# A change to a kernel

A Trainium2 kernel in raw Bass. Each change is traced through the code before it is run; then its result is given, and at the end why.

## The inputs

From the reference program:

~~~python
D_MODEL = 1024
BATCH = 1
SEQ = 256
DEPTH = 2
MEM_LEN = 256
D_FF = 2816
LN_EPS = 1e-5
RMS_EPS = 1e-6
ROPE_THETA = 10000.0
DEEPNORM_ALPHA = (2 * DEPTH) ** 0.25
DEEPNORM_BETA = (8 * DEPTH) ** -0.25
Q_BLOCK = 128
NEG_INF = -1e30
N_BRANCHES = 4
GMLP_CHUNK = 128
GMLP_GROUPS = 4
GMLP_WIDTH = 512
GMLP_GROUP_DIM = GMLP_WIDTH // GMLP_GROUPS
CONV_WIDTH = 512
CONV_K = 3
MLA_HEADS = 8
MLA_Q_RANK = 256
MLA_KV_RANK = 128
MLA_NOPE = 64
MLA_ROPE = 32
MLA_V = 64
NSA_HEADS = 8
NSA_KV_GROUPS = 2
NSA_HPG = NSA_HEADS // NSA_KV_GROUPS
NSA_DIM = 64
NSA_KV_WIDTH = NSA_KV_GROUPS * NSA_DIM
CMP_BLOCK = 32
CMP_STRIDE = 16
SLC_BLOCK = 64
SLC_TOPK = 8
WINDOW = 512
XATTN_HEADS = 4
XATTN_DIM = 128
IN_SPLITS = (GMLP_WIDTH, GMLP_WIDTH,
             CONV_WIDTH, CONV_WIDTH, CONV_WIDTH,
             MLA_Q_RANK, MLA_KV_RANK, MLA_ROPE,
             NSA_HEADS * NSA_DIM) + (NSA_KV_WIDTH,) * 6 + (NSA_HEADS * 3,) + (D_MODEL,) * N_BRANCHES
IN_WIDTH = sum(IN_SPLITS)
def setup_inputs(seed=0):
    out = dict(first_inputs(seed))
    for name, value in second_inputs(seed + 1).items():
        if name != "x":
            out[name + "_2"] = value
    return out
def setup_inputs(seed=0):
    import zlib
    import numpy as np
    out = dict(_drawn_inputs(seed))
    spreads = {}
    factors = {'b_in': 5.232,
     'gmlp_ln_g': 8.0,
     'gmlp_ln_b': 8.0,
     'gmlp_bs': 8.0,
     'mla_qnorm_g': 8.0,
     'mla_kvnorm_g': 8.0,
     'nsa_pe_k': 25.384,
     'nsa_pe_v': 8.0,
     'ple_norm_2': 14.339,
     'gla_gate_bias_2': 3.507,
     'gla_head_norm_2': 3.908,
     'lru_conv_b_2': 3.083,
     'lru_ba_2': 64.0,
     'lru_bx_2': 42.167,
     'hgrn_lb_logits_2': 8.0,
     'hgrn_head_norm_2': 2.842}
    for name, (base, spread) in spreads.items():
        noise = np.random.default_rng([zlib.crc32(name.encode()), seed]).standard_normal(out[name].shape)
        drawn = base * np.exp(spread * noise) if base else spread * noise
        out[name] = __import__('jax').numpy.asarray(drawn.astype(out[name].dtype))
    for name, factor in factors.items():
        out[name] = (out[name] * factor).astype(out[name].dtype)
    return out
~~~

## The kernel

This version passes the check below. Parts that the changes do not touch are left out, as marked.

~~~python
from contextlib import ExitStack
import numpy as np
import concourse.bass as bass
from concourse import mybir
P = 128
F32 = mybir.dt.float32
F32R = mybir.dt.float32r
BF16 = mybir.dt.bfloat16
ACT = mybir.ActivationFunctionType
ALU = mybir.AluOpType
AX = mybir.AxisListType
D = 1024
T = 256
DC = D // P
TT = T // P
FF = 2816
FC = FF // P
DEPTH = 2
ALPHA = float((2 * DEPTH) ** 0.25)
LN_EPS, RMS_EPS = 1e-5, 1e-6
# ... lines 21 to 23 left out
Z_CC, Z_CH, Z_CB, Z_U, Z_N = 18, 22, 26, 30, 34
Z_UP, UP_CHUNKS = 21, 14
Z_GATES = 4 * DC
# ... lines 27 to 29 left out
RING = 4
# ... lines 31 to 46 left out
def count_blocks():
    ffn = 3 * FC
    first = (2 * ffn + Z_N + 3 + Z_GATES + 4 * 4 + DC
# ... lines 50 to 117 left out
    after = (p[None] > p[:, None]) * NEG
# ... lines 119 to 128 left out
    def up(self, key, k=1):
        self.n[key] = self.n.get(key, 0) + k
        return self.value(key)
# ... lines 132 to 141 left out
def build_program(nc, stream, small, table, masks, mix_w, mix_b, wcmp, x_in, mem_in, p_in, out):
# ... lines 143 to 146 left out
    with ctx:
        def sb(name, shape, dt=F32):
            return ctx.enter_context(nc.sbuf_tensor(name, shape, dt))
        def sem(name):
            return ctx.enter_context(nc.semaphore(name))
# ... lines 152 to 154 left out
        X = sb("X", [P, DC, T])
        XHB = sb("XHB", [P, DC, T + 2], F32R)
        XLB = sb("XLB", [P, DC, T + 2], F32R)
        XH, XL = XHB[:, :, 0:T], XLB[:, :, 0:T]
        W8 = sb("W8", [P, DC, T])
# ... lines 160 to 162 left out
        BH = sb("BH", [P, DC, T], F32R)
        BL = sb("BL", [P, DC, T], F32R)
# ... lines 165 to 176 left out
        S2 = sb("S2", [P, 512])
        S3 = sb("S3", [P, 512])
        S4 = sb("S4", [P, 512])
        EPS = sb("EPS", [P, 4])
# ... lines 181 to 187 left out
        VCs = sb("VCs", [CMP, P])
        VCB = sb("VCB", [P, 4, P])
        c8 = sb("c8", [P, 6, 8])
        LB = sb("LB", [P, 3, DC])
        LC = sb("LC", [P, 5, 4])
        BB = sb("BB", [P, 2, 2])
        Y = ctx.enter_context(nc.psum_tensor("Y", [P, 4, 512], F32))
        R = ctx.enter_context(nc.psum_tensor("R", [P, RING, 512], F32))
        raw_landed = [sem(f"raw_landed{i}") for i in range(RAW)]
        hi_done, lo_done, block_begun = sem("hi_done"), sem("lo_done"), sem("block_begun")
# ... lines 198 to 204 stand in the diff
        lam_abs, gate_abs, gate_ln, cum_ready, cum_exp, k_decayed = (sem("lam_abs"), sem("gate_abs"), sem("gate_ln"),
                                                                     sem("cum_ready"), sem("cum_exp"), sem("k_decayed"))
        lconv_done, lconv_hi, lconv_split = sem("lconv_done"), sem("lconv_hi"), sem("lconv_split")
        lam_ready, lru_a, lru_var, lru_sqrt = sem("lam_ready"), sem("lru_a"), sem("lru_var"), sem("lru_sqrt")
        gelu_arg, gelu_tanh, tanh_done = sem("gelu_arg"), sem("gelu_tanh"), sem("tanh_done")
        f_bounded, f_logged, states_done = sem("f_bounded"), sem("f_logged"), sem("states_done")
        o_squared, o_rstd = sem("o_squared"), sem("o_rstd")
        outs_scaled, outs_hi, outs_split = sem("outs_scaled"), sem("outs_hi"), sem("outs_split")
        act_step, dve_step = sem("act_step"), sem("dve_step")
        dve_act, dve_pe, act_dve, act_pe = sem("dve_act"), sem("dve_pe"), sem("act_dve"), sem("act_pe")
        scores_ready, pt_ready, o_ready, o_taken, y_ready = (sem("scores_ready"), sem("pt_ready"), sem("o_ready"),
                                                             sem("o_taken"), sem("y_ready"))
        out_stored, pool_const = sem("out_stored"), sem("pool_const")
        aside_ready, aside_taken = sem("aside_ready"), [sem(f"aside_taken{i}") for i in range(4)]
        lat_sq, lat_rstd, lat_scaled, lat_hi, lat_split = (sem("lat_sq"), sem("lat_rstd"), sem("lat_scaled"), sem("lat_hi"),
                                                           sem("lat_split"))
        v_centred, v_sq, v_rstd, v_normed = (sem("v_centred"), sem("v_sq"), sem("v_rstd"), sem("v_normed"))
        cx_built, kc_copied, vc_copied, kc_roped, q_roped = (sem("cx_built"), sem("kc_copied"), sem("vc_copied"),
                                                             sem("kc_roped"), sem("q_roped"))
        place_built, q_up, kv_up, ws_masked = sem("place_built"), sem("q_up"), sem("kv_up"), sem("ws_masked")
        cs_shifted, cs_exp, cmp_done = sem("cs_shifted"), sem("cs_exp"), sem("cmp_done")
        conv_split, us_split = sem("conv_split"), sem("us_split")
# ... lines 227 to 229 left out
        def tab(name, rows=P):
            a, n = tabs[name]
            return TB[0:rows, a:a + n]
        ONES, IDF = tab("ones"), tab("ident")
        QM = Z[:, 0:8, :]
        VM = W8[:, 0:4, :].rearrange("p (a b) t -> p a (b t)", a=2)
        VT = W8[:, 4:8, :].rearrange("p (a b) t -> p a (b t)", a=2)
        KX = O[:, 0:2, :].rearrange("p a (l n) -> p (a l) n", n=CMP)
        VX = O[:, 2:4, :].rearrange("p a (l n) -> p (a l) n", n=CMP)
        KM = M
# ... lines 240 to 245 stand in the diff
        ROOTS_G = [(S2, S3), (flat(G[:, 0, 0:2, :]), flat(G[:, 0, 2:4, :]))]
        ROOTS_H = [(S2, S3), (flat(O[:, 0:2, :]), flat(O[:, 2:4, :]))]
        def mla_unit(h):
            return dict(q=QM[:, h, :], k=KM[:, h, :], v=lambda kt: VM[:, kt, h * 64:h * 64 + 64], row=64 * (h % 2), width=64,
                        c=h // 2, first=True, last=h % 2 == 1, opens=h % 2 == 0, gate=None, scale=96 ** -0.5, full=False)
        def nsa_unit(u):
            c, br, g = u // 4, u // 2 % 2, u % 2
            k = Z_KS if br == 0 else Z_KW
            s = slice(64 * g, 64 * g + 64)
            return dict(q=Z[s, Z_Q + c, :], k=Z[s, k, :], v=lambda kt: VSW[:, 2 * br + kt, s], row=64 * g, width=64, c=c,
                        first=False, last=u % 4 == 3, opens=u % 4 == 0, gate=3 * (4 * g + c) + 1 + br, scale=0.125, full=False)
        def cross_unit(h):
            return dict(q=Z[:, 4 + h, :], k=Z[:, h, :], v=lambda kt: Z[:, 8 + 2 * kt:10 + 2 * kt, :].rearrange(
                "p a t -> p (a t)")[:, h * P:h * P + P], row=0, width=P, c=h, first=True, last=True, opens=True, gate=None,
# ... lines 260 to 262 left out
        def _(sp):
            sp.dma_start(raw[:, 0, :], stream[0]).then_inc(raw_landed[0], 16)
            for h in range(2):
                sp.dma_start(X[:, 4 * h:4 * h + 4, :], x_in[:, 4 * h:4 * h + 4, :]).then_inc(x_landed[h], 16)
# ... lines 267 to 280 left out
        def _(pool):
            pool.memset(ZB[:, :], 0.0).then_inc(pool_const, 1)
            pool.memset(EPS[:, 0:1], LN_EPS).then_inc(pool_const, 1)
            pool.memset(EPS[:, 1:2], RMS_EPS).then_inc(pool_const, 1)
            pool.memset(EPS[:, 2:3], 1.0).then_inc(pool_const, 1)
            pool.memset(EPS[:, 3:4], 1e-19).then_inc(pool_const, 1)
# ... lines 287 to 299 left out
        def _(pe):
            t = Tally()
            t.n.update(block=0, chunk=0)
            def claim():
                m = t.n["chunk"]
                t.up("chunk")
                b = m % RING
                if m >= RING:
                    pe.wait_ge(bank_taken[b], t.value(("round", b)))
                t.up(("round", b))
                return R[:, b, :]
# ... lines 311 to 314 left out
            def three(o, w, hi, lo, start, stop, begins=False, end=None):
# ... lines 316 to 320 left out
                if end is not None:
                    i.then_inc(end, 1)
            def dense(hi, lo, k_tiles=DC, ready=None, width=T):
                s = weights()
                for j in range(8 // k_tiles):
                    o = claim()
                    for k in range(k_tiles):
                        if ready is not None and j == 0:
                            ready(k)
                        a = (j * k_tiles + k) * P
                        three(o[:, 0:width], (slice(None), s, slice(a, a + P)), hi[:, k, :], lo[:, k, :], k == 0,
                              k == k_tiles - 1, begins=j == 0 and k == 0, end=chunk_ready if k == k_tiles - 1 else None)
            def together(n, hi, lo, ready, width=T):
# ... lines 334 to 337 left out
                for k in range(DC):
                    ready(k)
                    for j, (s, o) in enumerate(zip(slots, outs)):
# ... lines 341 to 348 left out
                        if k == DC - 1:
                            i.then_inc(chunk_ready, 1)
            def tokens_major(hi, lo, per=2, tiles=DC, between=None):
                o = [claim(), claim()]
                for b in range(tiles // per):
                    s = weights()
                    for kk in range(per):
                        k = b * per + kk
                        for tt in range(TT):
# ... lines 358 to 365 left out
                            if last:
                                i.then_inc(chunk_ready, 1)
                    if between is not None:
                        between(b)
            def from_dve(k=1):
                pe.wait_ge(dve_pe, t.up(dve_pe, k))
            def from_act(k=1):
                pe.wait_ge(act_pe, t.up(act_pe, k))
            def taken(m):
                pe.wait_ge(bank_taken[m % RING], m // RING + 1)
            def split_ready(k):
                from_dve()
            def spare_of(stage, name):
# ... lines 379 to 381 left out
                return Y[:, n % 4, :]
            def copied_of(stage, name):
                n = aside_number(stage, name)
                pe.wait_ge(aside_taken[n % 4], n // 4 + 1)
            def need(s, k=1):
                pe.wait_ge(s, t.up(s, k))
            def piece_ready(k):
                if k % 2 == 0:
                    need(outs_split)
            def means(wait):
                o = claim()
# ... lines 393 to 428 stand in the diff
                        up_pair()
                        down(j)
                    t.leave(trips)
                up_pair()
                down(FC - 2)
                down(FC - 1, end=y_ready)
            def stats(n, wait):
                o = claim()
                for c in range(n[0]):
                    wait(c)
                    i = pe.matmul(o[:, 0:T], ONES, n[1](c), start=c == 0, stop=c == n[0] - 1, skip_group_check=True)
                i.then_inc(chunk_ready, 1)
            def norm(n, src, mean, wait=None, centring=None, scaling=None):
                if mean:
# ... lines 443 to 445 left out
                stats((n, lambda c: W8[:, c, :]), lambda c: from_act())
                if scaling is not None:
                    scaling()
            def scores(u, a):
                S = Y[:, u % 2, :]
                if a["full"]:
                    for tt in range(TT):
                        i = pe.matmul(S[:, tt * T:tt * T + T], a["q"][:, tt * P:tt * P + P], a["k"], start=True, stop=True,
                                      skip_group_check=True)
# ... lines 455 to 469 left out
            def values(u, a):
# ... lines 471 to 480 left out
                lo = 0 if a["full"] else P
# ... lines 482 to 493 left out
            def scores_pair(u, a, b):
# ... lines 495 to 499 left out
                for x, v in enumerate((a, b)):
                    pe.matmul(S[x][:, P:3 * P], v["q"][:, P:T], v["k"], start=False, stop=True,
                              skip_group_check=True).then_inc(scores_ready, 1)
# ... lines 503 to 538 left out
            def mixer(l):
                base = t.n["chunk"]
                def evicted(c):
                    m = z_chunk(base, c)
                    pe.wait_ge(bank_taken[m % RING], m // RING + 1)
                spare = lambda name: spare_of(l, name)
                copied = lambda name: copied_of(l, name)
                def sums(name, srcs):
# ... lines 547 to 576 left out
                def up():
                    pe.wait_ge(lat_split, l + 1)
                    for _ in range(2):
                        dense(BH, BL, k_tiles=2)
                    s = weights()
                    for j in range(4):
                        three(claim()[:, 0:T], (slice(None), s, slice(j * P, j * P + P)), BH[:, 2, :], BL[:, 2, :], True, True,
                              begins=j == 0, end=chunk_ready)
                    for tt in range(TT):
                        o, sl = claim(), (slice(None), s, slice(512, 1024))
                        h, lo = BH[:, 2, tt * P:tt * P + P], BL[:, 2, tt * P:tt * P + P]
                        pe.matmul(o, h, wh[sl], start=True, stop=False)
                        pe.matmul(o, lo, wh[sl], start=False, stop=False)
                        pe.matmul(o, h, wl[sl], start=False, stop=True).then_inc(chunk_ready, 1)
                    pe.wait_ge(place_built, l + 1)
                    o = spare("place")
                    pe.matmul(o[:, 0:T], tab("place", 64), S1[0:64, :], start=True, stop=True).then_inc(aside_ready, 1)
# ... lines 594 to 605 left out
                def token_mix():
# ... lines 607 to 609 left out
                    for g in range(4):
                        o = spare(f"mix{g}")
                        a = g * P
                        for tt in range(TT):
                            c = slice(tt * P, tt * P + P)
                            pe.matmul(o[:, c], ONES[0:1, :], BSR[:, a:a + P], start=True, stop=False, skip_group_check=True)
                            i = pe.matmul(o[:, c], VT[:, tt, g * P:g * P + P], WS[:, g, :], start=False, stop=True,
                                          skip_group_check=True)
# ... lines 618 to 683 left out
                first = t.n["chunk"]
# ... lines 685 to 687 left out
            def cross():
# ... lines 689 to 693 left out
                first = t.n["chunk"]
# ... lines 695 to 697 left out
            def gla():
# ... lines 699 to 701 left out
                def evicted(m):
                    pe.wait_ge(bank_taken[(base + m) % RING], (base + m) // RING + 1)
# ... lines 704 to 759 left out
                for j in range(2):
                    o = spare(f"ss{j}")
                    need(o_squared)
                    pe.matmul(o, ONES, flat(M[:, 2 * j:2 * j + 2, :]), start=True, stop=True).then_inc(aside_ready, 1)
                dense(XH, XL)
                first = t.n["chunk"]
# ... lines 766 to 769 left out
            def hgrn():
                base = t.n["chunk"]
                spare = lambda name: spare_of("hgrn", name)
                def evicted(m):
                    pe.wait_ge(bank_taken[(base + m) % RING], (base + m) // RING + 1)
# ... lines 775 to 784 left out
                def outer(j):
                    copied_of("hgrn", f"kt{j}")
                    kv = [spare(f"kv{j}a"), spare(f"kv{j}b")]
                    for m in range(2):
                        for h in range(2):
                            for r in range(2):
                                a, w, k = slice(64 * r, 64 * r + 64), (2 * m + h) * P, (2 * m + h) * P
                                v = (2 * j + h) * P
                                i = pe.matmul(kv[r][:, w:w + P], KT[a, j, k:k + P], V[a, m, v:v + P], start=True, stop=True,
                                              skip_group_check=True)
                                if m == 1 and h == 1:
                                    i.then_inc(aside_ready, 1)
                def read(j):
# ... lines 798 to 800 left out
                    for h in range(2):
                        for n in range(4):
                            a, w = (2 * n + h) * P, h * T + n * 64
                            i = pe.matmul(o[:, w:w + 64], S[:, a:a + P], Z[:, 2 * j + h, n * 64:n * 64 + 64], start=True, stop=True,
                                          skip_group_check=True)
                    i.then_inc(aside_ready, 1)
                def head_sums(j):
                    o = spare(f"ss{j}")
                    need(o_squared)
                    pe.matmul(o, ONES, PR[:, j % 2, :], start=True, stop=True).then_inc(aside_ready, 1)
# ... lines 811 to 848 left out
                for c in range(16):
                    dense(XH, XL)
                    aside(c)
                first = t.n["chunk"]
                together(3, BH, BL, piece_ready)
                for _ in range(DC - 3):
                    dense(BH, BL)
                return first
            pe.wait_ge(pool_const, 5)
            xs = lambda c: X[:, c, :]
            ffn("first")
            pe.wait_ge(small_landed, 48)
            from_act()
            for l in range(DEPTH):
                norm(DC, xs, True, lambda c: from_dve())
                first = mixer(l)
                from_dve()
                dense(BH, BL)
                def mem_keys():
                    dense(BH, BL)
                    dense(BH, BL)
                def mem_values():
                    dense(BH, BL)
# ... lines 872 to 880 stand in the diff
                ffn("rms")
                norm(DC, None, False)
                gla() if l == 0 else hgrn()
                ffn("rms")
                def project():
                    pe.wait_ge(p_split, l + 1)
                    for _ in range(2):
                        dense(BH[:, 2:4, :], BL[:, 2:4, :], k_tiles=2)
                norm(DC, None, False, scaling=project)
                together(2, XH, XL, split_ready)
                for c in range(DC - 2):
                    dense(XH, XL)
# ... lines 893 to 895 left out
        def _(act):
            t = Tally()
            t.n.update(hi=0, chunk=0, begun=1)
            def split_next():
                n = t.n["hi"]
# ... lines 901 to 905 left out
                t.up("hi")
                act.activation(wh[:, n % SPLIT, :], raw[:, n % RAW, :], ACT.Copy).then_inc(hi_done, 1)
            def step(i):
                i.then_inc(act_step, 1)
                act.wait_ge(act_step, t.up(act_step))
# ... lines 911 to 916 left out
            def from_dve(k=1):
                act.wait_ge(dve_act, t.up(dve_act, k))
            def chunk():
                m = t.n["chunk"]
                act.wait_ge(chunk_ready, t.up("chunk"))
                t.up(("round", m % RING))
                return m, R[:, m % RING, :]
            def skip(k):
                for _ in range(k):
                    m = t.n["chunk"]
                    t.up("chunk")
                    t.up(("round", m % RING))
            def take(i, m, wait=True):
                i.then_inc(bank_taken[m % RING], 1)
                if wait:
                    act.wait_ge(bank_taken[m % RING], t.value(("round", m % RING)))
# ... lines 933 to 938 left out
            def need(s, k=1):
                act.wait_ge(s, t.up(s, k))
            def roots(stage, j, buffers):
                o = ready_of(stage, f"ss{j}")
                v, y = buffers[j % 2]
                step(act.activation(v[:, 0:512], o, ACT.Ln, scale=1.0 / 128 if stage == "gla" else 1.0 / 512, bias=EPS[:, 1:2]))
                act.activation(y[:, 0:512], v[:, 0:512], ACT.Exp, scale=-0.5).then_inc(o_rstd, 1)
            def piece(c, gain):
                from_dve()
                give_dve(act.activation(XH[:, c, :], X[:, c, :], ACT.Identity, scale=gain(c)))
                if c % 2 == 1:
                    act.activation(flat(W8[:, c - 1:c + 1, :]), flat(X[:, c - 1:c + 1, :]), ACT.Square).then_inc(x_squared, 1)
            def pieces(gain, bias=None):
                act.preload_act_table_set("natural_log_exp_and_others")
                if bias is not None:
                    give_dve(act.activation(XHB[:, :, T:T + 2], bias.unsqueeze(2).to_broadcast([P, DC, 2]), ACT.Copy))
                for c in range(DC):
                    piece(c, gain)
            def last_splits(gain):
                for c in range(DC - 1):
                    split_next()
                    if c == 0:
                        act.preload_act_table_set("natural_log_exp_and_others")
                    for p in {1: (0,), 2: (1, 2), 3: (3,), 4: (4,), 5: (5,), 6: (6, 7)}.get(c, ()):
# ... lines 963 to 972 stand in the diff
                def gate(j):
                    e, a = EB[:, j % 2, :], M[:, 2 + j % 2, :]
                    if kind == "first":
                        m, o = chunk()
                        a = o[:, 0:T]
                        skip(1)
                    else:
                        from_dve()
                        skip(2)
                    if kind == "ln":
                        step(act.activation(a, a, ACT.Identity, bias=BB[:, j % 2, 0:1]))
                    give_dve(act.activation(e, a, ACT.Tanh, scale=0.5))
                def rounded(j):
                    from_dve()
                    give_dve(act.activation(HH[:, j % 2, :], HID[:, j % 2, :], ACT.Copy))
                def pair(j):
                    gate(j)
                    split_next()
# ... lines 991 to 996 stand in the diff
                    rounded(0)
                    split_next()
                    split_next()
                else:
                    split_next()
                    late_root(eps)
                    split_next()
                    gate(0)
                    rounded(0)
                per = {"hi": BODY, "chunk": 8, "begun": BODY, act_dve: 8, dve_act: 4 if kind == "first" else 8,
                       **{("round", b): 2 for b in range(RING)}, **{("raw", r): 32 for r in range(RAW)}}
                if kind == "ln":
                    per[act_step] = 4
                with act.Fori(0, (FC - 2) // 4) as it:
                    t.enter(it, per)
                    for j in range(4):
                        pair(j + 1)
                    t.leave((FC - 2) // 4)
                if late is not None:
                    late()
                pair(FC - 1)
            def rstd(n, scale, eps, width=T):
                m, o = chunk()
                step(act.activation(S2[:, 0:width], o[:, 0:width], ACT.Ln, scale=scale, bias=EPS[:, eps:eps + 1]))
                give_dve(act.activation(S3[:, 0:width], S2[:, 0:width], ACT.Exp, scale=-0.5))
# ... lines 1022 to 1040 left out
            def softmax(u, a):
# ... lines 1042 to 1044 left out
                for tt in range(TT):
                    i = act.activation(PR[:, b, cuts[tt]:cuts[tt + 1]], S[:, cuts[tt]:cuts[tt + 1]], ACT.Exp, scale=a["scale"],
                                       bias=nm[:, b, tt:tt + 1], accum_out=ls[:, b, tt:tt + 1])
# ... lines 1048 to 1070 left out
            def plain(dst, scale=1.0, wait=False):
                m, o = chunk()
                take(act.activation(dst, o[:, 0:T], ACT.Copy, scale=scale), m, wait)
            def mixer(l):
                def z(c):
                    split_next()
                    m, o = chunk()
                    take(act.activation(Z[:, c, :], o[:, 0:T], ACT.Identity, bias=col(f"b_in{l}", c)), m, wait=False)
                base = t.n["chunk"]
                def evicted(c):
                    m = z_chunk(base, c)
                    act.wait_ge(bank_taken[m % RING], m // RING + 1)
                ready = lambda name: ready_of(l, name)
                took = lambda i, name: took_of(i, l, name)
                def root(name, at, scale, eps, sem_):
                    o = ready(name)
                    step(act.activation(S2[:, at:at + T], o[:, 0:T], ACT.Ln, scale=scale, bias=EPS[:, eps:eps + 1]))
                    act.activation(S3[:, at:at + T], S2[:, at:at + T], ACT.Exp, scale=-0.5).then_inc(sem_, 1)
                def up():
                    for _ in range(3):
                        split_next()
                    skip(8)
                    for j in range(4):
                        m, o = chunk()
                        act.activation(KM[0:64, 2 * j, :], o[0:64, 0:T], ACT.Copy)
                        take(act.activation(KM[64:128, 2 * j + 1, :], o[64:128, 0:T], ACT.Copy), m, wait=False)
                    for tt in range(TT):
                        m, o = chunk()
                        take(act.activation(VM[:, tt, :], o, ACT.Copy), m, wait=False)
                    o = ready("place")
                    act.activation(KM[64:128, 0:8:2, :], o[64:128, 0:T].unsqueeze(1).to_broadcast([64, 4, T]),
                                   ACT.Copy).then_inc(kv_up, 1)
                    took(act.activation(KM[0:64, 1:8:2, :], o[0:64, 0:T].unsqueeze(1).to_broadcast([64, 4, T]), ACT.Copy), "place")
                def aside(c):
# ... lines 1105 to 1112 left out
                    if c == 7:
                        for j in range(3):
                            act.wait_ge(lat_scaled, 3 * l + j + 1)
                            act.activation(BH[:, j, :], W8[:, j, :], ACT.Copy).then_inc(lat_hi, 1)
# ... lines 1117 to 1149 left out
                def gate(b, c):
# ... lines 1151 to 1153 left out
                    take(act.activation(G[:, b % 2, c, :], o[:, 0:T], ACT.Tanh, scale=0.5, bias=NB_IN[:, j:j + 1]), m, wait=False)
# ... lines 1155 to 1185 left out
            def cross():
                for tt in range(TT):
                    m, o = chunk()
                    take(act.activation(Z[:, 8 + 2 * tt:10 + 2 * tt, :].rearrange("p a t -> p (a t)"), o, ACT.Copy), m, wait=False)
# ... lines 1190 to 1194 left out
                act.sem_inc(act_pe, 1)
# ... lines 1196 to 1200 left out
            def piece_hi(j, src):
                need(outs_scaled)
                act.activation(flat(BH[:, 2 * j:2 * j + 2, :]), src, ACT.Copy).then_inc(outs_hi, 1)
            def gla(after):
# ... lines 1205 to 1209 left out
                def twice(z, second, func, **how):
# ... lines 1211 to 1213 left out
                    take(act.activation(second, o[:, 0:T], func, **how), m, wait=False)
# ... lines 1215 to 1228 left out
                act.activation(LC[:, 3, :], LC[:, 3, :], ACT.Ln, bias=EPS[:, 2:3]).then_inc(gate_ln, 1)
# ... lines 1230 to 1234 left out
                act.activation(e, e, ACT.Ln, bias=EPS[:, 2:3]).then_inc(gate_ln, 1)
# ... lines 1236 to 1262 left out
                for tt in range(TT):
                    m, o = chunk()
                    take(act.activation(flat(Z[:, 26 + 2 * tt:28 + 2 * tt, :]), o, ACT.Copy), m, wait=False)
# ... lines 1266 to 1272 left out
                for j in range(2):
                    o = ready_of("gla", f"o{j}")
                    act.activation(flat(M[:, 2 * j:2 * j + 2, :]), o, ACT.Square).then_inc(o_squared, 1)
# ... lines 1276 to 1291 left out
            def hgrn(after):
                base = t.n["chunk"]
                def evicted(m):
                    act.wait_ge(bank_taken[(base + m) % RING], (base + m) // RING + 1)
                def silu_part(c):
# ... lines 1297 to 1300 left out
                    act.activation(W8[:, c % 8, :], o[:, 0:T], ACT.Tanh, scale=0.5).then_inc(tanh_done, 1)
                def logs(b):
                    need(f_bounded)
                    v = W8[:, 4 * b:4 * b + 4, :]
                    act.activation(v, v, ACT.Ln).then_inc(f_logged, 1)
# ... lines 1306 to 1314 left out
                def values(b):
                    for tt in range(TT):
                        m, o = chunk()
                        v = G[:, 1, :, :].rearrange("p (t b c) k -> p t b (c k)", t=2, b=2)[:, tt, b, :]
                        take(act.activation(v, o, ACT.Copy), m, wait=False)
# ... lines 1320 to 1350 left out
                for c in range(8):
                    split_next()
                    m, o = chunk()
                    take(act.activation(Z[:, 8 + c, :], o[:, 0:T], ACT.Tanh, scale=0.5), m, wait=False)
# ... lines 1355 to 1412 left out
            for l in range(DEPTH):
                rms = lambda: norm(DC, xs, False, 1.0 / D, 1, None, XH)
# ... lines 1415 to 1431 left out
                act.wait_ge(bank_taken[m % RING], t.value(("round", m % RING)))
                for c in range(DC):
# ... lines 1434 to 1436 left out
                    act.sem_inc(act_dve, 1)
                    t.up(act_dve)
            norm(DC, xs, False, 1.0 / D, 1, None, None)
            for q in range(4):
                act.wait_ge(stored_ready, 2 * q + 2)
                act.dma_start(out[:, 2 * q:2 * q + 2, :], X[:, 2 * q:2 * q + 2, :]).then_inc(out_stored, 16)
            act.wait_ge(out_stored, 64)
        @block.vector
        def _(dve):
            t = Tally()
            t.n.update(chunk=0)
            def step(i):
                i.then_inc(dve_step, 1)
                dve.wait_ge(dve_step, t.up(dve_step))
            def give_act(i):
                i.then_inc(dve_act, 1)
                dve.wait_ge(dve_act, t.up(dve_act))
# ... lines 1454 to 1458 left out
            def chunk():
                m = t.n["chunk"]
                dve.wait_ge(chunk_ready, t.up("chunk"))
                t.up(("round", m % RING))
                return m, R[:, m % RING, :]
            def skip(k):
                for _ in range(k):
                    m = t.n["chunk"]
                    t.up("chunk")
                    t.up(("round", m % RING))
            def take(i, m):
                i.then_inc(bank_taken[m % RING], 1)
                dve.wait_ge(bank_taken[m % RING], t.value(("round", m % RING)))
            def taken():
                m = t.n["chunk"] - 1
                dve.wait_ge(bank_taken[m % RING], t.value(("round", m % RING)))
            tt_, ts_, stt = dve.tensor_tensor, dve.tensor_scalar, dve.scalar_tensor_tensor
            def split_hidden(j):
                h = HID[:, j % 2, :]
                from_act()
                give_pe(tt_(HL[:, j % 2, :], h, HH[:, j % 2, :].bitcast(F32), ALU.subtract))
            def hidden_first(j):
                e, h = EB[:, j % 2, :], HID[:, j % 2, :]
                from_act()
                m, o = chunk()
                take(stt(e, e, 1.0, o[:, 0:T], ALU.add, ALU.mult), m)
                m, o = chunk()
                take(stt(h, e, 0.25, o[:, 0:T], ALU.mult, ALU.mult), m)
# ... lines 1487 to 1503 stand in the diff
                step(tt_(a, o[:, 0:T], S3[:, 0:T], ALU.mult))
# ... lines 1505 to 1510 stand in the diff
                tt_(v, o[:, 0:T], S4[:, 0:T], ALU.mult)
                take(ts_(b3, o[:, T:T + 1], 0.25, None, ALU.mult), m)
                give_act(stt(h, v, b3, e, ALU.add, ALU.mult))
                split_hidden(j)
            def ffn(kind, late=None, gain=None, bias=None):
                hidden = {"first": hidden_first, "rms": hidden_rms, "ln": hidden_ln}[kind]
# ... lines 1517 to 1523 stand in the diff
                        if 2 <= j < 2 + DC:
                            scaled(j - 2)
                else:
                    per = {"chunk": 8, dve_pe: 4, act_dve: 8, dve_act: 4 if kind == "first" else 8,
                           **{("round", b): 2 for b in range(RING)}}
                    with dve.Fori(0, (FC - 2) // 4) as it:
                        t.enter(it, per)
                        for j in range(4):
                            hidden(j + 1)
                        t.leave((FC - 2) // 4)
                if late is not None:
                    late()
                hidden(FC - 1)
# ... lines 1537 to 1567 stand in the diff
                late_root(LN_EPS)
            def ready_of(stage, name):
                n = aside_number(stage, name)
                dve.wait_ge(aside_ready, n + 1)
                return Y[:, n % 4, :]
            def took_of(i, stage, name):
                n = aside_number(stage, name)
                i.then_inc(aside_taken[n % 4], 1)
                dve.wait_ge(aside_taken[n % 4], n // 4 + 1)
            def need(s, k=1):
                dve.wait_ge(s, t.up(s, k))
            def give(i, s):
                i.then_inc(s, 1)
                dve.wait_ge(s, t.up(s))
            def roots(stage, j, buffers, o2, gain):
                need(o_rstd)
                o = ready_of(stage, f"ss{j}")
                v, y = (b[:, 0:512] for b in buffers[j % 2])
                w = S4[:, 0:512]
                took_of(ts_(v, o, 1.0 / 128 if stage == "gla" else 1.0 / 512, RMS_EPS, ALU.mult, ALU.add), stage, f"ss{j}")
# ... lines 1588 to 1602 left out
            def add_chunks(alpha, gain=None):
                for c in range(DC):
                    m, o = chunk()
                    take(stt(X[:, c, :], X[:, c, :], alpha, o[:, 0:T], ALU.mult, ALU.add), m)
                    if gain is not None:
                        dve.sem_inc(dve_act, 1)
# ... lines 1609 to 1621 left out
            def norm(n, src, mean, scale, eps, gain, bias, hi, lo, between=0, behind=0):
                if mean:
                    m, o = chunk()
                    for c in range(n):
# ... lines 1626 to 1628 left out
                        else:
                            take(i, m)
                            dve.sem_inc(dve_act, 1)
# ... lines 1632 to 1673 left out
            def attention(units, filler):
                for u in range(len(units) + 2):
# ... lines 1676 to 1680 left out
                    if u >= 2 and units[u - 2]["last"]:
                        dve.wait_ge(o_ready, t.up(o_ready))
                        dve.tensor_copy(O[:, units[u - 2]["c"], :], Y[:, 3, 0:T]).then_inc(o_taken, 1)
                        dve.wait_ge(o_taken, t.up(o_taken))
            def attention_pairs(units, filler):
                for p in range(len(units) // 2 + 1):
# ... lines 1687 to 1693 left out
                    if p > 0 and units[2 * p - 1]["last"]:
                        dve.wait_ge(o_ready, t.up(o_ready))
                        dve.tensor_copy(O[:, units[2 * p - 1]["c"], :], Y[:, 3, 0:T]).then_inc(o_taken, 1)
# ... lines 1697 to 1703 left out
            def mixer(l):
                base = t.n["chunk"]
                def evicted(c):
                    m = z_chunk(base, c)
                    dve.wait_ge(bank_taken[m % RING], m // RING + 1)
# ... lines 1709 to 1713 left out
                def refine(name, at, scale, eps, sem_, value):
# ... lines 1715 to 1745 left out
                dve.sem_inc(aside_taken[aside_number(l, "v_mean") % 4], 1)
# ... lines 1747 to 1763 left out
                dve.sem_inc(kc_copied, 1)
# ... lines 1765 to 1768 left out
                dve.sem_inc(vc_copied, 1)
# ... lines 1770 to 1791 left out
                dve.sem_inc(q_up, 1)
                skip(UP_CHUNKS - 8 + Z_N - Z_UP - 1)
                heads = lambda tt: PR[:, 0, tt * P:tt * P + P].rearrange("p (h n) -> p h n", n=CMP)
                for tt in range(TT):
# ... lines 1796 to 1802 left out
                    dve.sem_inc(cs_shifted, 1)
# ... lines 1804 to 1812 left out
                dve.sem_inc(cmp_done, 1)
# ... lines 1814 to 1851 left out
                dve.sem_inc(dve_act, 1)
# ... lines 1853 to 1856 left out
                dve.sem_inc(dve_pe, 1)
# ... lines 1858 to 1874 left out
            def gla(after):
                c = mixer0_chunks()
                base = t.n["chunk"]
                def evicted(m):
                    dve.wait_ge(bank_taken[(base + m) % RING], (base + m) // RING + 1)
# ... lines 1880 to 1934 left out
                dve.sem_inc(states_done, 1)
# ... lines 1936 to 1969 left out
            def hgrn(after):
                base = t.n["chunk"]
                def evicted(m):
                    dve.wait_ge(bank_taken[(base + m) % RING], (base + m) // RING + 1)
# ... lines 1974 to 2008 left out
                def states(j):
# ... lines 2010 to 2023 left out
                    dve.sem_inc(states_done, 1)
# ... lines 2025 to 2071 left out
            for l in range(DEPTH):
                ln = lambda i: norm(DC, xs, True, 1.0 / D, LN_EPS, lambda c: col(f"ln{i}_g{l}", c),
                                    lambda c: col(f"ln{i}_b{l}", c), XH, XL)
                def late_ln_ffn(i):
                    gain, bias = lambda c: col(f"ln{i}_g{l}", c), lambda c: col(f"ln{i}_b{l}", c)
# ... lines 2077 to 2094 left out
            for l in range(DEPTH):
                for c in range(DC):
                    piece_of_x(c, lambda c: col(f"ffn_g{l}_0", c))
                def rms(gain, behind=0):
# ... lines 2099 to 2254 left out
~~~

## The check

Each version is built for the chip and then run in the instruction-level simulator with its race detector on. The run must end, and the outputs must be finite and agree with the reference within bounds. A version can fail by a data race, a semaphore race, a deadlock, NaN or inf, wrong values, a read of memory that it has not written, or a refusal by the build. The simulator fills memory that was never written with NaN and refuses most reads of bytes that still belong to an earlier tile.

## Change 1, to the kernel above

~~~diff
--- before.py
+++ after.py
@@ -198,7 +198,7 @@
         chunk_ready = sem("chunk_ready")
         bank_taken = [sem(f"bank_taken{i}") for i in range(RING)]
         small_landed, x_landed, wcmp_landed = sem("small_landed"), [sem("x_landed0"), sem("x_landed1")], sem("wcmp_landed")
-        mean_ready, x_squared, sq_summed = sem("mean_ready"), sem("x_squared"), sem("sq_summed")
+        x_squared, sq_added, sum_ready = sem("x_squared"), sem("sq_added"), sem("sum_ready")
         lb_shifted, lb_exp, stored_ready = sem("lb_shifted"), sem("lb_exp"), sem("stored_ready")
         mix_landed, in_landed = sem("mix_landed"), sem("in_landed")
         p_split = sem("p_split")
@@ -240,6 +240,7 @@
         BSR = PTS[0:1, 1, :]
         WC = G[:, :, :, :].rearrange("p a c t -> p a (c t)")
         HH, HL = BH, BL
+        SQ = Y[:, 3, T:2 * T]
         EB = M
         HID = W8
         flat = lambda v: v.rearrange("p a t -> p (a t)")
@@ -393,36 +394,42 @@
                 for c in range(DC):
                     wait(c)
                     i = pe.matmul(o[:, 0:T], ONES, X[:, c, :], start=c == 0, stop=c == DC - 1, skip_group_check=True)
-                i.then_inc(mean_ready, 1)
-                return o
-            def ffn(kind, sums=None):
+                i.then_inc(chunk_ready, 1)
+            def ffn(kind, mean=None):
                 hi, lo, width = (XHB, XLB, T + 2) if kind == "ln" else (XH, XL, T)
-                for b in range(4):
+                def opened(b):
                     pe.matmul(Y[:, b, :], ZB[:, 0:P], ZB[:, :], start=True, stop=False, skip_group_check=True)
+                if kind == "first":
+                    for b in range(4):
+                        opened(b)
+                if kind == "ln":
+                    means(mean)
                 def up_pair():
                     dense(hi, lo, width=width)
                     dense(hi, lo, width=width)
-                def down(f, end=None):
+                def down(f, end=None, opens=False):
+                    if opens:
+                        for b in range(3):
+                            opened(b)
                     from_dve()
+                    if opens:
+                        opened(3)
                     s = weights()
                     for c in range(DC):
                         three(Y[:, c // 2, (c % 2) * T:(c % 2) * T + T], (slice(None), s, slice(c * P, c * P + P)),
                               HH[:, f % 2, :], HL[:, f % 2, :], False, False, begins=c == 0,
                               end=end if c % 2 == 1 else None)
-                if kind == "rms":
-                    sums = claim()
                 together(2, hi, lo, split_ready, width)
                 trips = (FC - 2) // 4
                 if kind != "first":
                     trips -= 1
+                    need(sq_added, 3)
+                    for c in range(2):
+                        i = pe.matmul(SQ, ONES, W8[:, c, :], start=c == 0, stop=c == 1, skip_group_check=True)
+                    i.then_inc(sum_ready, 1)
                     for j in range(4):
-                        dense(hi, lo, width=width)
-                        if j == 0:
-                            need(sq_summed)
-                            pe.matmul(sums[:, T:2 * T], ONES, W8[:, 0, :], start=True, stop=True,
-                                      skip_group_check=True).then_inc(chunk_ready, 1)
-                        dense(hi, lo, width=width)
-                        down(j)
+                        up_pair()
+                        down(j, opens=j == 0)
                 with pe.Fori(0, trips) as it:
                     t.enter(it, {"block": BODY, "chunk": 8, dve_pe: 4, **{("round", b): 2 for b in range(RING)}})
                     for j in range(4):
@@ -872,9 +879,9 @@
                     tokens_major(BH, BL)
                 norm(DC, xs, True, lambda c, f=first: taken(f + c), centring=mem_keys, scaling=mem_values)
                 first = cross()
-                ffn("ln", means(lambda c, f=first: taken(f + c)))
+                ffn("ln", lambda c, f=first: taken(f + c))
                 if l + 1 < DEPTH:
-                    ffn("ln", means(lambda c: from_dve()))
+                    ffn("ln", lambda c: from_dve())
                 else:
                     norm(DC, xs, True, lambda c: from_dve())
             for l in range(DEPTH):
@@ -963,10 +970,8 @@
                         piece(p, gain)
                 skip(DC)
             def late_root(eps):
-                m = t.n["chunk"]
-                act.wait_ge(chunk_ready, m + 4)
-                skip(1)
-                step(act.activation(S2[:, 0:T], R[:, m % RING, T:2 * T], ACT.Ln, scale=1.0 / D, bias=EPS[:, eps:eps + 1]))
+                need(sum_ready)
+                step(act.activation(S2[:, 0:T], SQ, ACT.Ln, scale=1.0 / D, bias=EPS[:, eps:eps + 1]))
                 give_dve(act.activation(S3[:, 0:T], S2[:, 0:T], ACT.Exp, scale=-0.5))
                 act.preload_act_table_set("exp_and_others")
             def ffn(kind, late=None, eps=None):
@@ -991,6 +996,8 @@
                     rounded(j)
                     split_next()
                     split_next()
+                if kind == "ln":
+                    skip(1)
                 split_next()
                 if kind == "first":
                     gate(0)
@@ -1487,17 +1494,19 @@
                 dve.sem_inc(dve_act, 1)
                 t.up(dve_act)
                 split_hidden(j)
-            def hidden_rms(j):
+            def hidden_rms(j, opens=False):
                 e, h, a, v = EB[:, j % 2, :], HID[:, j % 2, :], M[:, 2 + j % 2, :], HID[:, 2 + j % 2, :]
                 m, o = chunk()
                 give_act(tt_(a, o[:, 0:T], S3[:, 0:T], ALU.mult))
+                if opens:
+                    step(stt(S4[:, 0:T], S3[:, 0:T], 0.25, S3[:, 0:T], ALU.mult, ALU.mult))
                 from_act()
                 take(stt(e, e, 1.0, o[:, 0:T], ALU.add, ALU.mult), m)
                 m, o = chunk()
                 take(tt_(v, o[:, 0:T], S4[:, 0:T], ALU.mult), m)
                 give_act(tt_(h, e, v, ALU.mult))
                 split_hidden(j)
-            def hidden_ln(j):
+            def hidden_ln(j, opens=False):
                 e, h, a, v = EB[:, j % 2, :], HID[:, j % 2, :], M[:, 2 + j % 2, :], HID[:, 2 + j % 2, :]
                 b1, b3 = BB[:, j % 2, 0:1], BB[:, j % 2, 1:2]
                 m, o = chunk()
@@ -1505,6 +1514,8 @@
                 take(dve.tensor_copy(b1, o[:, T:T + 1]), m)
                 dve.sem_inc(dve_act, 1)
                 t.up(dve_act)
+                if opens:
+                    step(ts_(S4[:, 0:T], S3[:, 0:T], 0.25, None, ALU.mult))
                 from_act()
                 step(stt(e, e, 1.0, a, ALU.add, ALU.mult))
                 m, o = chunk()
@@ -1517,7 +1528,10 @@
                 def scaled(c):
                     step(stt(X[:, c, :], X[:, c, :], gain(c), S3[:, 0:T], ALU.mult, ALU.mult))
                     step(ts_(X[:, c, :], X[:, c, :], bias(c), None, ALU.add))
-                hidden(0)
+                if kind == "first":
+                    hidden(0)
+                else:
+                    hidden(0, opens=True)
                 if kind == "ln":
                     for j in range(1, FC - 1):
                         hidden(j)
@@ -1537,31 +1551,30 @@
             def piece_of_x(c, gain):
                 from_act()
                 give_pe(stt(XL[:, c, :], X[:, c, :], gain(c), XH[:, c, :].bitcast(F32), ALU.mult, ALU.subtract))
+                if c in (4, 6, 7):
+                    need(x_squared, 2 if c == 4 else 1)
+                    w = flat(W8[:, 0:2, :])
+                    give(tt_(w, w, flat(W8[:, 2 * (c // 2) - 2 if c < 7 else 6:2 * (c // 2) if c < 7 else 8, :]), ALU.add), sq_added)
             def late_root(eps):
-                need(x_squared, 4)
-                step(tt_(flat(W8[:, 0:4, :]), flat(W8[:, 0:4, :]), flat(W8[:, 4:8, :]), ALU.add))
-                step(tt_(flat(W8[:, 0:2, :]), flat(W8[:, 0:2, :]), flat(W8[:, 2:4, :]), ALU.add))
-                give(tt_(W8[:, 0, :], W8[:, 0, :], W8[:, 1, :], ALU.add), sq_summed)
                 from_act()
-                m = t.n["chunk"]
-                skip(1)
-                v, y, w, q = S2[:, 0:T], S3[:, 0:T], S4[:, T:2 * T], S4[:, 0:T]
-                take(ts_(v, R[:, m % RING, T:2 * T], 1.0 / D, eps, ALU.mult, ALU.add), m)
+                v, y, w = S2[:, 0:T], S3[:, 0:T], S4[:, T:2 * T]
+                step(ts_(v, SQ, 1.0 / D, eps, ALU.mult, ALU.add))
                 step(tt_(w, y, y, ALU.mult))
                 step(stt(w, w, -0.5, v, ALU.mult, ALU.mult))
                 step(stt(y, w, 1.5, y, ALU.add, ALU.mult))
-                if eps == RMS_EPS:
-                    step(stt(q, y, 0.25, y, ALU.mult, ALU.mult))
-                else:
-                    step(ts_(q, y, 0.25, None, ALU.mult))
             def entry_ln(gain, bias):
                 from_act()
                 step(tt_(XLB[:, :, T:T + 2], bias.unsqueeze(2).to_broadcast([P, DC, 2]), XHB[:, :, T:T + 2].bitcast(F32),
                          ALU.subtract))
-                m = t.n["chunk"]
-                need(mean_ready)
+                m, o = chunk()
                 for c in range(DC):
-                    give_act(stt(X[:, c, :], R[:, m % RING, 0:T], -1.0 / D, X[:, c, :], ALU.mult, ALU.add))
+                    i = stt(X[:, c, :], o[:, 0:T], -1.0 / D, X[:, c, :], ALU.mult, ALU.add)
+                    if c < DC - 1:
+                        give_act(i)
+                    else:
+                        take(i, m)
+                        dve.sem_inc(dve_act, 1)
+                        t.up(dve_act)
                     if c > 0:
                         piece_of_x(c - 1, gain)
                 piece_of_x(DC - 1, gain)
~~~

### Trace

1. The hunks in order.
 - Semaphores: `mean_ready` and `sq_summed` go; `sq_added` and `sum_ready` come. The count stays equal.
 - `SQ = Y[:, 3, T:2 * T]`, the upper half of Y's bank 3.
 - PE: `means` increments `chunk_ready`. Opening of Y moves into `down(0)` for non-first kinds, the rms `claim()` goes, and two SQ matmuls follow `together`.
 - PE calls: `ffn("ln", lambda ...)`.
 - ACT: `late_root` waits on `sum_ready` and reads SQ; `skip(1)` stays only for "ln".
 - DVE: `hidden_rms` and `hidden_ln` build S4 under `opens`. `piece_of_x` adds squares at c = 4, 6, 7. `late_root` reads SQ. `entry_ln` consumes the mean chunk.

2. Do the three engines still count the same chunks? In rms, PE no longer claims `sums`, ACT no longer skips, and DVE's `late_root` no longer skips: 0, 0, 0. In ln, PE's `means` claims one and signals `chunk_ready` once, ACT does `skip(1)`, and DVE calls `chunk()` in `entry_ln`: 1, 1, 1. ACT's skip sits before the first gate, as the old one did, and its neighbour `split_next` uses no chunk. `late_root` has no chunk use left, so ordinals agree at `gate(0)` and `hidden(0)`.

3. Is the mean bank released exactly once? `entry_ln` runs c = 0..6 with `give_act(i)`, and c = 7 with `take(i, m)` followed by `dve.sem_inc(dve_act, 1)` and `t.up(dve_act)`. That makes 8 increments of `dve_act` for the 8 ACT pieces, and one of `bank_taken[m % RING]`. Each earlier STT is waited for by `give_act`, so all reads of the bank are complete. The in-place write of X waits for `chunk_ready`, attached to the last mean matmul. The skill's tensor page states that matmuls complete in program order, so all X reads are finished.

4. Ring occupancy in ln. With the mean at chunk m, `together(2)` takes m+1 and m+2, and `up_pair` takes m+3 and m+4. Chunk m+4 reuses the mean's bank and waits for a take that `entry_ln` performs before any hidden work. In rms the four chunks m..m+3 are the whole ring, and their predecessors are taken by DVE or ACT code ahead of this ffn. No cycle arises here.

5. The incremental adds. At c = 4 the slice is 2:4, at c = 6 it is 4:6, and at c = 7 it is 6:8; each is added into W8[:, 0:2]. ACT squares at its c = 1, 3, 5, 7, incrementing `x_squared` to 1, 2, 3, 4. DVE needs 2, then 3, then 4. At c = 4 pairs 0:2 and 2:4 are finished. At c = 6 the square of 4:6 was issued before piece 6. At c = 7 the square follows ACT's `give_dve`, and ACT waits on nothing further from DVE before it. ACT still writing W8[:, 4:6] or W8[:, 6:8] is disjoint from DVE's operands of the moment. `give` waits for each add, so the in-place sums are ordered. `sq_added` reaches 3 per ffn, matching `need(sq_added, 3)`. After three adds, channels 0 and 1 together hold all eight squares, and two matmuls with start at c = 0 and stop at c = 1 sum them.

6. Could DVE stall at c = 4 in `entry_ln` while ACT waits for it? DVE has given centring 0..5 by then, since `piece_of_x(c-1)` follows centring c. ACT's pieces up to 5 can run, so `x_squared` 2 arrives. At c = 7 all 8 have been given. Closed.

7. Could the SQ matmul wait on weights that ACT withholds inside `late_root`? It follows `together(2)`, which needs two blocks. Formerly the sum matmul followed one more dense block, so the need has shrunk by one. ACT's `split_next` calls before `late_root` are not moved. `together` itself waits for 8 increments of `dve_pe`, from the pieces; each `give_pe` precedes its add. PE then waits for `sq_added`, which DVE reaches without PE. Then `sum_ready` goes to ACT, ACT to DVE, and DVE to PE through `hidden(0)`: a chain, not a loop.

8. Does SQ disturb live data in bank 3? The Trainium skill's PSUM page states that a start matmul clears the written-bits over the whole bank and written quadrants, leaving bytes. Y is not yet opened for this ffn: `opened(0..2)` and `opened(3)` come later, in `down(0)`. Earlier Y results were consumed into X before the pieces, and `sq_added` transitively follows those DVE reads. `opened(3)` then rewrites all 512 columns with zeros and sets the bits, so `three(..., False, False)` accumulates onto zero. The remaining banks are opened before `from_dve()`, after the same `sq_added`.

9. Is `opened(3)` ordered after the reads of SQ? ACT's Ln is in `step`, then `give_dve`. DVE does `from_act()`, then `step(ts_(v, SQ, ...))`, later `hidden(0, opens=True)` and `split_hidden(0)` with `give_pe`. PE's `from_dve()` in `down(0)` is the ninth after the eight of `together`, and so is that increment. `opened(3)` stands after it. ACT and DVE reads are ordered against each other by `from_act`, so no same-bank collision occurs. While they read bank 3, PE may write R banks and Y banks 0..2 only, which is allowed.

10. W8 after the sum: `hidden(0)` writes HID channels 0 and 2. DVE reaches it only after `from_act()`, which ACT gives after `sum_ready`, attached to the second SQ matmul. PE's read of W8[:, 0:2] is over.

11. S4. The kernel previously made q in `late_root`; now `hidden(0)` makes S4[:, 0:T] under `step`, before its first use in `v`. rms uses 0.25·S3·S3, ln 0.25·S3, identical to the removed branches. S3 is refined and stepped by then. `dve_step` is not in the `per` of DVE's `Fori`; the added step lies in trip 0, outside that loop, so no tally changes inside it. `hidden_first` is called without `opens`, matching its signature.

12. Operand legality: SQ is fp32 [P, 256] in PSUM, and each DVE or ACT instruction reads at most one PSUM tensor. Matmul operands ONES and W8 are in SBUF. `means` returns nothing and no printed caller uses a result. The body of `norm` on PE (lines 443 to 445) is left out; nothing printed contradicts its own chunk accounting.

13. Weighing: the riskiest new access is SQ inside the accumulator's bank 3. It is closed by `from_dve()` before `opened(3)`, and by `need(sq_added, 3)` before the write. Chunk counts, square counts and S4 timing agree. No fault stands on the printed lines, so the forecast is a pass.

Verdict before the run: it passes the check (chance of passing: 88 in 100).

### Result

The version passed the check. It also gave the right result on a Trainium2 chip.

## Why change 1 passed

A near version failed with a data race:

~~~text
PsumBankConflict: PSUM bank conflict (core 0): DVE READ(Y) and the earlier PE WRITE(Y) both use PSUM bank 0, partitions 0-31, and nothing orders them: the earlier instruction is PE instruction #6213 and engine DVE is only synchronized with PE instructions through #6194.
Prior Instruction I-5081 :  PE Matmult out=[dt.float32@Y_set:[[2048, 128], [1, 512]]] in=[dt.bfloat16@ZB_set:[[512, 128], [1, 512]], dt.bfloat16@ZB_set:[[512, 128], [1, 128]]] start_tensor_calc=True stop_tensor_calc=False tile_size=(128, 128) tile_position=(0, 0) 
[cut]
~~~

From that version to this one:

~~~diff
--- before.py
+++ after.py
@@ -400,6 +400,7 @@
                 def opened(b):
                     pe.matmul(Y[:, b, :], ZB[:, 0:P], ZB[:, :], start=True, stop=False, skip_group_check=True)
-                for b in range(4 if kind == "first" else 3):
-                    opened(b)
+                if kind == "first":
+                    for b in range(4):
+                        opened(b)
                 if kind == "ln":
                     means(mean)
@@ -407,7 +408,10 @@
                     dense(hi, lo, width=width)
                     dense(hi, lo, width=width)
-                def down(f, end=None):
+                def down(f, end=None, opens=False):
+                    if opens:
+                        for b in range(3):
+                            opened(b)
                     from_dve()
-                    if f == 0 and kind != "first":
+                    if opens:
                         opened(3)
                     s = weights()
@@ -426,5 +430,5 @@
                     for j in range(4):
                         up_pair()
-                        down(j)
+                        down(j, opens=j == 0)
                 with pe.Fori(0, trips) as it:
                     t.enter(it, {"block": BODY, "chunk": 8, dve_pe: 4, **{("round", b): 2 for b in range(RING)}})
~~~

The easiest break is the zeroing of Y's banks. Before the change, `ffn("ln", means(...))` evaluated `means` as an argument, so its `wait(c)` calls ran before the ffn body opened Y. The change passes a lambda instead, so those waits now run inside the body.

The near version called `opened(b)` for banks 0 to 2 at the top of `ffn`, ahead of `means(mean)`. Its message shows such a write: a PE matmul from `ZB_set` with `start_tensor_calc=True`, PE #6213, in bank 0. DVE was synchronized with PE only through #6194, and nothing ordered its read of Y with that write. The read is likely DVE taking the previous ffn's result, as at `ffn("ln", lambda c: from_dve())`; the message does not name the place.

Here `down(j, opens=j == 0)` opens banks 0 to 2 after `need(sq_added, 3)`. DVE sends that count from `piece_of_x`, after its work on the X chunks, so the old result has been read. Bank 3 also holds SQ, and `opened(3)` stands after `from_dve()`, behind both engines' SQ reads.

The rule comes from the message: accesses of two engines to one bank and partitions must be ordered. The Trainium skill's PSUM page agrees.

The trace in hindsight. The forecast was right. Step 8 decided it: banks 0 to 2 are opened after `sq_added`, which follows DVE's reads of the old Y. It gave this one sentence and missed that the old order came from `means` running as an argument. Step 9 closed bank 3 correctly. "Earlier Y results were consumed into X before the pieces" rests partly on left-out lines, and step 12 left the PE body of `norm` open. The pass settles both for the simulator; the right result on the chip is a separate run.

To carry over. When an argument that contained waits becomes a lambda called inside the body, check which waits still precede each PSUM write there, above all the start matmuls that zero banks another engine may still be reading.
